# Transformer trunk with meta tokens, pooling mix, differential attention and gated feed-forward

A Trainium2 kernel in Tile, and a series of changes to it. Each change is traced through the code, then its result is given.

The kernel runs a residual stream of 272 tokens (256 sequence tokens, then 16 meta tokens) by 1024 channels through feed-forward blocks, a pooling mixer and attention, with channels on partitions in eight tiles `h[j]`. Most weights stream through six `raw` buffers, mainly on the SP queue, and are split into F32R high and low parts by the Activation and Vector engines, and `mm3` forms a product of such parts from three matmuls. `pool_mix` computes `z` per token block and the last 32 tokens of each group in `ze`, then applies `bands`, scaled by the per-token norm `r2`, to get `ys[j]`. The line `tc.manual_schedule(...)` keeps PE, Activation, DVE and SP each in the order in which the code writes them, while tile slots and tracked reads and writes order work between engines. PSUM banks come from the eight `bank` buffers of `ps` through most of the kernel.

## The inputs

The reference program's inputs, by name, type and shape:

~~~text
x: float32 [1, 256, 1024]
meta_tokens: float32 [16, 1024]
ffn_norm_pre: float32 [2, 2, 1024]
ffn_norm_post: float32 [2, 2, 1024]
ffn_w1: float32 [2, 2, 1024, 2816]
ffn_w3: float32 [2, 2, 1024, 2816]
ffn_w2: float32 [2, 2, 2816, 1024]
mix_norm_pre: float32 [2, 1024]
mix_norm_post: float32 [2, 1024]
pool_w: float32 [1, 4, 256, 256]
pool_b: float32 [1, 4, 256]
pool_scale: float32 [1, 1024]
attn_w_qkv: float32 [1, 1024, 3072]
attn_w_o: float32 [1, 1024, 1024]
attn_lambda_q1: float32 [1, 64]
attn_lambda_k1: float32 [1, 64]
attn_lambda_q2: float32 [1, 64]
attn_lambda_k2: float32 [1, 64]
attn_subln: float32 [1, 128]
~~~

## The kernel

This version passes the check below. Parts that the changes do not touch are left out, as marked.

~~~python
import math
from contextlib import ExitStack
import concourse.bass as bass
import concourse.tile as tile
from concourse import mybir
from concourse._compat import with_exitstack
from concourse.masks import make_identity
F32 = mybir.dt.float32
F32R = mybir.dt.float32r
AF = mybir.ActivationFunctionType
ALU = mybir.AluOpType
ENG = mybir.EngineType
PSUM = bass.MemoryType.PSUM
P = 128
D = 1024
NK = D // P
NMETA = 16
SEQ = 256
L = NMETA + SEQ
FF = 2816
NB = FF // P
H = 8
HD = 64
EPS = 1e-6
WINDOWS = (2, 4, 8, 16)
NEG = -3.0e38
LAMBDA_INIT = 0.8 - 0.6 * math.exp(-0.3)
UNIT = 1024
W2_CUT = (8, 7, 7)
RAW_BUFS = 6
WT_BUFS = 8
SLACK = 1
BETWEEN = 1
LAST_REFILL = (1, 0)
OUT_FIRST = 2
OUT_REFILL = (1, 1, 1, 1, 1)
OUT_HELD = 5
OUT_TABLE = 2
OUT_VECTOR = (2, 3)
EXACT = {L: 0, SEQ: 1}
FIRST_UNITS = 6
WARM_START = 8
UPLACE = 1
YORDER = (2, 0, 1, 3)
RMS_REFILL = (1, 1, 1)
SUM_REFILL = 0
AHEAD = (0, 3, 4, 4, 4)
O1 = (0, 1, 2, 3, 4, 5, 6, 7)
O3 = (3, 4, 0, 5, 1, 6, 2, 7)
OA = (4, 5, 0, 6, 1, 7, 2, 3)
ORDER = (O1, O3, OA, OA, OA)
WARM0 = 14
WARM2 = 1
EARLY = (0, 3)
BESIDE = (4, 1, 2, 5)
REFILL = (0, 0, 0, 0, 0, 0, 0, 2)
C_FPRE, C_FPOST, C_MPRE, C_MPOST, C_PB, C_PS, C_SUB, C_META = 0, 32, 64, 80, 96, 104, 112, 113
C_ALL = 120
class Weights:
    def __init__(self, nc, raw_pool, pool, units):
        self.nc, self.raw_pool, self.pool, self.units = nc, raw_pool, pool, units
        self.raws, self.parts, self.firsts = {}, {}, {}
        self.loaded = self.highs = self.done = self.used = self.made = self.taken = 0
    def _load(self):
        u = self.loaded
        src = self.units[u][0]
        n = self.units[u][1]
        self.raws[u] = self.raw_pool.tile([P, UNIT], F32, tag="raw", name="raw")
        self.nc.sync.dma_start(out=self.raws[u][:, :n], in_=src)
        self.loaded += 1
    def _first(self, k):
        cuts = sorted({6 * k, 6 * k + 6, 8 * ((6 * k + 5) // 8)} | ({3} if k == 0 else set()))
        cuts = [c for c in cuts if 6 * k <= c <= 6 * k + 6]
        return [(a // 8, slice(a % 8 * P, a % 8 * P + (b - a) * P)) for a, b in zip(cuts, cuts[1:])]
    def first_load(self, k, engines):
        for (u, at), engine in zip(self._first(k), engines):
            if u not in self.raws:
                self.raws[u] = self.raw_pool.tile([P, UNIT], F32, tag="raw", name="raw")
                self.loaded += 1
            engine.dma_start(out=self.raws[u][:, at], in_=self.units[u][0][:, at])
    def first_high(self, k):
        for u, at in self._first(k):
            if u == self.highs:
                hi = self.pool.tile([P, UNIT], F32R, tag="whi", name="whi", bufs=WT_BUFS + 1)
                self.parts[u] = self.firsts[u] = [hi, self.pool.tile([P, UNIT], F32R, tag="wlo", name="wlo")]
# ... lines 86 to 97 left out
    def load_ahead(self, upto=10 ** 9):
        while self.loaded < min(len(self.units), self.done + RAW_BUFS, upto):
            self._load()
    def _high(self):
# ... lines 102 to 107 left out
        hi = self.pool.tile([P, UNIT], F32R, tag="whi", name="whi", bufs=WT_BUFS + 1)
        self.nc.scalar.copy(out=hi[:, :n], in_=self.raws[u][:, :n])
        self.parts[u] = [hi, None]
    def split(self, count=1):
        while count and self.done < len(self.units):
# ... lines 113 to 117 left out
            lo = self.pool.tile([P, UNIT], F32R, tag="wlo", name="wlo")
# ... lines 119 to 121 left out
            self.made += 1
            count -= 1
            self.load_ahead()
    def take(self):
        u = self.used
        while u >= FIRST_UNITS and self.done <= u:
            self.split()
        self.used += 1
        self.taken += 1
        return self.parts.pop(u)
    def refill(self, limit=1, held=SLACK):
        self.split(max(0, min(limit, self.taken - held + WT_BUFS - self.made)))
class Banks:
    def __init__(self, pools):
        self.pools, self.at = pools, 0
    def __call__(self):
        self.at += 1
        return self.pools[(self.at - 1) % len(self.pools)].tile([P, 512], F32, tag="bank", name="bank")
@with_exitstack
def trunk(ctx, tc, ht, w13a, w13b, w2t, w2n, wqkva, wqkv, wo, wp, lamv, mask, band, gpost, out):
    nc = tc.nc
    ctx.enter_context(tc.manual_schedule(engines={ENG.PE, ENG.Activation, ENG.DVE, ENG.SP}))
    const = ctx.enter_context(tc.tile_pool(name="const", bufs=1))
    act = ctx.enter_context(tc.tile_pool(name="act", bufs=1))
    raw_pool = ctx.enter_context(tc.tile_pool(name="raw", bufs=RAW_BUFS))
    wt = ctx.enter_context(tc.tile_pool(name="wt", bufs=WT_BUFS))
    tmp = ctx.enter_context(tc.tile_pool(name="tmp", bufs=2))
    units = []
    early = ExitStack()
    bands = early.enter_context(tc.tile_pool(name="bands", bufs=1, side="right")).tile([P, 4, 176], F32, name="bands")
    wps = []
    def up_units(i, b):
        return [(w13b[i, b - 3, c], 1024) for c in range(2)]
    def ffn_units(i):
# ... lines 156 to 158 left out
        for j in range(NK):
            at = 0
            for m in W2_CUT:
                units.append((w2t[i, j, :, at * P:(at + m) * P], m * P))
                at += m
    ffn_units(0)
# ... lines 165 to 170 left out
    for b in range(3, NB):
        units.extend(up_units(3, b))
        units.append((w2n[b - 3], 1024))
    units.extend((w2n[b], 1024) for b in range(NB - 3, NB))
    w = Weights(nc, raw_pool, wt, units)
    hv = act.tile([P, C_ALL + NK * L], F32, name="h")
# ... lines 177 to 179 left out
    btall = act.tile([P, NK, L], F32, name="bt")
# ... lines 181 to 184 left out
    ones = const.tile([P, P], F32, name="ones")
    nc.gpsimd.memset(ones, -0.5 / D)
    ones_r = const.tile([P, P], F32R, name="ones_r")
    nc.vector.tensor_copy(ones_r, ones)
    ones_e = const.tile([P, P], F32, name="ones_e")
    nc.gpsimd.memset(ones_e, -0.5 / P)
    eps_c = const.tile([P, 1], F32, name="eps_c")
    nc.gpsimd.memset(eps_c, EPS)
    zero_c = const.tile([P, 1], F32, name="zero_c")
    nc.gpsimd.memset(zero_c, 0.0)
    ident = const.tile([P, P], F32, name="ident")
    make_identity(nc, ident)
    dummy = const.tile([P, 1], F32, name="dummy")
    nc.scalar.activation(out=dummy, in_=eps_c, func=AF.Abs_reciprocal_sqrt)
    half = const.tile([P, 32], F32, name="half")
    pbs = const.tile([P, NK], F32, name="pbs")
    psg = const.tile([P, NK], F32, name="psg")
    subg = const.tile([P, 1], F32, name="subg")
    pfirst = const.tile([P, 2 * NK], F32, name="pfirst")
    pbg = const.tile([P, NK], F32, name="pbg")
    def mm3(out_ap, a, b, start, stop):
        nc.tensor.matmul(out_ap, lhsT=a[0], rhs=b[0], start=start, stop=False)
        nc.tensor.matmul(out_ap, lhsT=a[1], rhs=b[0], start=False, stop=False)
        nc.tensor.matmul(out_ap, lhsT=a[0], rhs=b[1], start=False, stop=stop)
    def wcol(parts, c, n=P):
        return parts[0][:, c:c + n], parts[1][:, c:c + n]
    def xcol(x, lo, hi):
        return x[0][:, lo:hi], x[1][:, lo:hi]
    def warm(bank, operand, count, n=256):
        idle = bank()
        for _ in range(count):
            nc.tensor.matmul(idle[:, :n], lhsT=operand[:, 0:P], rhs=operand[:, 0:n], start=True, stop=True)
    def newton(out, y, s, n, off):
        t = tmp.tile([P, L], F32, tag="nt", name="nt", bufs=1)[:, :n]
        nc.vector.tensor_tensor(t, y, y, ALU.mult)
        nc.vector.scalar_tensor_tensor(t, s, off, t, ALU.add, ALU.mult)
        nc.vector.scalar_tensor_tensor(out, t, 1.5, y, ALU.add, ALU.mult)
    def rsqrt_table(s, n, eps, tag, width=L):
        y = tmp.tile([P, width], F32, tag=f"ny{tag}", name="ny", bufs=1)[:, :n]
        nc.scalar.activation(out=y, in_=s, func=AF.Abs_reciprocal_sqrt, scale=-2.0, bias=eps_c if eps else zero_c)
        return y
    def rsqrt(s, n, eps, tag, width=L, ahead=None):
        y = rsqrt_table(s, n, eps, tag, width)
        if ahead is not None:
            table(ahead, y[:, 0:1])
        newton(y, y, s, n, -0.5 * EPS if eps else 0.0)
        return y
    def table(func, src):
        nc.scalar.activation(out=dummy, in_=src, func=func)
    class Residual:
        def __init__(self, post, gcol, pairs=None):
            self.post, self.g, self.pairs = post, gcol, pairs
            self.t = self.sq = None
            self.n = post.n if post else L
            self.acc = None
            self.x = [None] * NK
            self.hi = [None] * NK
        def begin(self):
            n = self.n
            for j, (a, b) in enumerate(self.post.ab):
                t = tmp.tile([P, L], F32, tag="rt", name="rt")
# ... lines 246 to 253 left out
        def refine(self):
            n, post = self.n, self.post
            post.begin_refine()
            t = tmp.tile([P, L], F32, tag="rt", name="rt")
# ... lines 258 to 261 left out
        def part(self, j, low):
            if self.pairs:
                return self.pairs[j][:, low * self.n:(low + 1) * self.n]
            return act.tile([P, L], F32R, tag=f"x{'lo' if low else 'hi'}{j}", name="x")
        def product(self, j):
            n = self.n
            t = tmp.tile([P, L], F32, tag="rt", name="rt")
            nc.vector.tensor_tensor(t[:, :n], self.post.bt[j][:, :n], self.post.r[:, :n], ALU.mult)
            self.t = t
        def tile(self, j, after=None):
            if self.t is None:
                self.product(j)
            n, g = self.n, vt[:, self.g + j:self.g + j + 1]
            hj = h[j][:, :n]
            nc.vector.tensor_tensor(hj, hj, self.t[:, :n], ALU.add)
            if self.post.r is None:
                self.post.finish()
            hi = self.hi[j]
            if hi is None:
                hi = self.part(j, 0)
                nc.scalar.mul(out=hi[:, :n], in_=hj, mul=g)
            sq = tmp.tile([P, L], F32, tag="rsq", name="rsq", bufs=3)
            nc.scalar.activation(out=sq[:, :n], in_=hj, func=AF.Square)
            self.t = None
            if after is not None:
                self.product(after)
            self.flush()
            self.sq = sq
            lo = self.part(j, 1)
            nc.vector.scalar_tensor_tensor(lo[:, :n], hj, g, hi[:, :n].bitcast(F32), ALU.mult, ALU.subtract)
            if after is None:
                self.flush()
            self.x[j] = (hi, lo)
        def flush(self):
# ... lines 296 to 299 left out
            acc = tmp.tile([P, L], F32, tag="acc", name="acc")
            nc.vector.tensor_tensor(acc[:, :n], self.acc[:, :n], sq[:, :n], ALU.add)
            self.acc = acc
    class Start(Residual):
        def begin(self):
            pass
        def tile(self, j, after=None):
            hi = act.tile([P, L], F32R, tag=f"xhi{j}", name="xhi")
            lo = act.tile([P, L], F32R, tag=f"xlo{j}", name="xlo")
            g = vt[:, self.g + j:self.g + j + 1]
            nc.scalar.mul(out=hi, in_=h[j], mul=g)
            w.first_high(j)
            nc.vector.scalar_tensor_tensor(lo, h[j], g, hi.bitcast(F32), ALU.mult, ALU.subtract)
            w.first_low(j)
            sq = tmp.tile([P, L], F32, tag="rsq", name="rsq", bufs=3)
            nc.scalar.activation(out=sq, in_=h[j], func=AF.Square)
            self.sq = sq
            self.x[j] = (hi, lo)
            self.flush()
            if j == 1:
                nc.vector.tensor_scalar(half, vt[:, C_FPOST:C_FPOST + 32], 0.5, None, ALU.mult)
    class Post:
        def __init__(self, n, gains, next_gain, ahead):
            self.n, self.gains, self.next, self.ahead, self.acc = n, gains, next_gain, ahead, None
            self.r = None
            self.near, self.nears = False, []
            self.ab = []
            self.bt = [None] * NK
            self.sq = [None] * NK
        def first(self, j, beside=False):
            if j >= self.ahead:
                return
            self.old(j, beside)
            n, g = self.n, vt[:, self.next + j:self.next + j + 1]
            b = act.tile([P, L], F32, tag=f"xhi{j}", name="b")
            if beside:
                nc.vector.tensor_scalar(b[:, :n], self.bt[j][:, :n], g, None, ALU.mult)
            else:
                nc.scalar.mul(out=b[:, :n], in_=self.bt[j][:, :n], mul=g)
            self.ab[j][1] = b
        def old(self, j, beside=False):
            n, g = self.n, vt[:, self.next + j:self.next + j + 1]
            a = act.tile([P, L], F32, tag=f"xlo{j}", name="a")
            if beside:
                nc.gpsimd.tensor_scalar(a[:, :n], h[j][:, :n], g, None, ALU.mult)
            else:
                nc.scalar.mul(out=a[:, :n], in_=h[j][:, :n], mul=g)
            self.ab.append([a, None])
        def new(self, j, y, gain, bias):
            b = act.tile([P, L], F32, tag=f"xhi{j}", name="b")
            nc.scalar.activation(out=b[:, :self.n], in_=y, func=AF.Identity, scale=gain, bias=bias)
            self.ab[j][1] = b
        def scaled(self, j, y, bias=None, vector=False):
            self.bt[j] = btall[:, j, :]
            o, g = self.bt[j][:, :self.n], self.gains[:, j:j + 1]
            if bias is None and vector:
                nc.vector.tensor_scalar(o, y, g, None, ALU.mult)
            elif bias is None:
                nc.scalar.mul(out=o, in_=y, mul=g)
            elif vector:
                nc.vector.tensor_scalar(o, y, g, bias, ALU.mult, ALU.add)
            else:
                nc.scalar.activation(out=o, in_=y, func=AF.Identity, scale=g, bias=bias)
        def squared(self, j, y, scale=1.0, bias=0.0, add=True):
            n = self.n
            sq = tmp.tile([P, L], F32, tag="sq", name="sq", bufs=3)
            nc.scalar.activation(out=sq[:, :n], in_=y, func=AF.Square, scale=scale, bias=bias)
            self.sq[j] = sq
            if add and j < NK - 1:
                self.add(j)
        def add(self, j):
            n, sq = self.n, self.sq[j]
            if self.acc is None:
                self.acc = sq
            else:
                acc = tmp.tile([P, L], F32, tag="pacc", name="pacc")
                nc.vector.tensor_tensor(acc[:, :n], self.acc[:, :n], sq[:, :n], ALU.add)
                self.acc = acc
        def rms(self, bank, eps, refill=0, apart=1):
            n = self.n
            s = bank()
            nc.tensor.matmul(s[:, :n], lhsT=ones, rhs=self.acc[:, :n], start=True, stop=False)
            for j in range(NK - apart, NK):
                nc.tensor.matmul(s[:, :n], lhsT=ones, rhs=self.sq[j][:, :n], start=False, stop=j == NK - 1)
            self.s, self.off = s[:, :n], -0.5 * EPS if eps else 0.0
            w.refill(refill, held=0)
            self.y = rsqrt_table(self.s, n, eps, "r1")
        def near_square(self, j, y):
            sq = tmp.tile([P, L], F32R, tag="rsq", name="sqr", bufs=3)
            nc.scalar.activation(out=sq[:, :self.n], in_=y, func=AF.Square)
            self.nears.append((j, sq))
        def rms_near(self, bank, eps=False):
            n = self.n
            self.near, self.eps = True, eps
            s = bank()
            nc.tensor.matmul(s[:, :n], lhsT=ones, rhs=self.acc[:, :n], start=True, stop=False)
            for j, sq in self.nears:
                nc.tensor.matmul(s[:, :n], lhsT=ones_r, rhs=sq[:, :n], start=False, stop=j == NK - 1)
            self.s, self.off = s[:, :n], -0.5 * EPS if eps else 0.0
            self.y = rsqrt_table(self.s, n, eps, "r1")
            w.refill(1, held=0)
        def exact(self):
            n = self.n
            nc.tensor.matmul(self.s, lhsT=ones, rhs=self.acc[:, :n], start=True, stop=True)
            self.y = rsqrt_table(self.s, n, self.eps, "r1e")
        def begin_refine(self):
            self.c = tmp.tile([P, L], F32, tag="nt", name="nt", bufs=1)[:, :self.n]
            nc.scalar.activation(out=self.c, in_=self.y, func=AF.Square)
        def slope(self):
            nc.vector.scalar_tensor_tensor(self.c, self.s, self.off, self.c, ALU.add, ALU.mult)
        def finish(self):
            self.r = tmp.tile([P, L], F32, tag="r1", name="r1", bufs=1)
            nc.vector.scalar_tensor_tensor(self.r[:, :self.n], self.c, 1.5, self.y, ALU.add, ALU.mult)
    def first_blocks(res, us, spans, sums, refill, order):
        taken = []
        def go(k, pairs, start=False, stop=False):
            while len(taken) <= (6 * k + 5) // 8:
                taken.append(w.take())
            for a, x in pairs:
                for q, n in enumerate(spans):
# ... lines 420 to 431 left out
        for i, k in enumerate(order):
            last = i == NK - 1
            res.tile(k, None if last else order[i + 1])
# ... lines 435 to 443 left out
            left = 6 if last else 6 * min(order[i + 1:]) // 8
            w.refill(refill[i], held=max(SLACK, len(taken) - left))
    class Gate:
        def __init__(self, n, r2, pool, per_block):
            self.n, self.r2, self.pool, self.per_block, self.paired = n, r2, pool, per_block, False
            self.parts = {}
        def scale(self, u1):
            a = tmp.tile([P, L], F32, tag="ua", name="ua", bufs=3)
            nc.vector.tensor_tensor(a[:, :self.n], self.sum(u1), self.r2[:, :self.n], ALU.mult)
            return a
        def sum(self, u):
            n = self.n
            if not self.paired:
                return u[:, :n]
            t = tmp.tile([P, L], F32, tag="nt", name="us", bufs=1)[:, :n]
            nc.vector.tensor_reduce(t, u[:, :2 * n].rearrange("p (a b) -> p b a", a=2), mybir.AxisListType.X, ALU.add)
            return t
        def silu(self, a):
            self.s = a
            nc.scalar.activation(out=a[:, :self.n], in_=a[:, :self.n], func=AF.Silu)
            return a
        def product(self, b, s, u3):
# ... lines 466 to 468 left out
            hi = self.pool.tile([P, n], F32R, tag="ghi" + name, name="ghi", bufs=bufs)
            lo = self.pool.tile([P, n], F32R, tag="glo" + name, name="glo", bufs=bufs)
# ... lines 471 to 473 left out
        def low(self):
            lo, s, hi = self.left
            nc.vector.tensor_tensor(lo, s[:, :self.n], hi.bitcast(F32), ALU.subtract)
        def group(self, us):
            ss = [self.silu(self.scale(us[2 * b])) for b in range(3)]
            left = []
            for b in range(3):
                self.product(b, ss[b], us[2 * b + 1])
                left.append(self.left)
            w.refill(1)
            for self.left in left:
                self.low()
            w.refill(1)
    def ffn(i, res, ps, post):
        n = L
        def bank():
            return ps.tile([P, 512], F32, tag="bank", name="bank")
        with tc.tile_pool(name=f"ffn{i}", bufs=1, reuse_waits="tile") as gp:
            us = [bank() for _ in range(6)]
            s2 = bank()
            first_blocks(res, us, [n] * 6,
                         lambda: nc.tensor.matmul(s2[:, :n], lhsT=ones, rhs=res.acc, start=True, stop=True),
                         REFILL, ORDER[i])
            r2 = rsqrt(s2[:, :n], n, True, "r2", ahead=AF.Silu)
            post.acc = tmp.tile([P, L], F32, tag="pacc", name="pacc")
# ... lines 499 to 501 left out
            for b in range(3, NB):
                u1, u3 = bank(), bank()
                for c, u in enumerate((u1, u3)):
# ... lines 505 to 507 left out
                    if c == 0:
                        s = gate.silu(gate.scale(u1))
                        w.refill(2)
                    else:
                        gate.product(b, s, u3)
                        w.refill(1)
                        gate.low()
            table(AF.Abs_reciprocal_sqrt, gate.s[:, 0:1])
            for j in range(NK):
# ... lines 517 to 520 left out
                for q, m in enumerate(W2_CUT):
                    parts = w.take()
                    for o in range(m):
                        if near:
                            a, x = wcol(parts, o * P), gate.parts[b]
                            nc.tensor.matmul(y[:, :n], lhsT=a[0], rhs=x[0], start=b == 0, stop=False)
                            nc.tensor.matmul(y[:, :n], lhsT=a[1], rhs=x[0], start=False, stop=b == NB - 1)
                            left.append((a[0], x[1]))
                        else:
                            mm3(y[:, :n], wcol(parts, o * P), gate.parts[b], b == 0, b == NB - 1)
                        b += 1
                    if j < NK - 1 or q == 0:
                        w.refill(2)
                if near:
                    post.near_square(j, y[:, :n])
# ... lines 536 to 539 left out
                post.squared(j, y[:, :n])
                if j < NK - 1:
                    post.scaled(j, y[:, :n])
                    post.first(j)
                if i == 0 and j in (2, 3, 4, 5):
                    for q in (2 * j - 4, 2 * j - 3):
                        wps.append(act.tile([P, 256], F32, tag=f"xhi{q}", name="wp"))
                        nc.sync.dma_start(out=wps[q], in_=wp[q // 4][:, (q % 4) * 256:(q % 4 + 1) * 256])
                        nc.gpsimd.tensor_scalar(wps[q], wps[q], vt[:, C_MPRE + q:C_MPRE + q + 1], None, ALU.mult)
                if i == 0 and j == 1:
                    nc.sync.dma_start(out=bands, in_=band)
            if not post.near:
                post.rms(bank, False, RMS_REFILL[i])
            post.scaled(NK - 1, y[:, :n])
    def pool_mix(old, ps, post):
        def bank():
            return ps.tile([P, 512], F32, tag="bank", name="bank")
# ... lines 557 to 560 left out
        idle = bank()
        warm(lambda: idle, ones, WARM0, P)
        def inner(j):
            g = j // 2
            for ti, (t0, t1) in enumerate(tok):
                nc.tensor.matmul(z[g // 2][ti][:, (g % 2) * 256:(g % 2 + 1) * 256],
                                 lhsT=h[j][:, t0:t1], rhs=wps[j], start=j % 2 == 0, stop=j % 2 == 1)
        def inner_ends():
            for j in (0, 2, 4, 6, 1, 3, 5, 7):
                g = slice(j // 2 * 32, j // 2 * 32 + 32)
                nc.tensor.matmul(ze[g, 0:256], lhsT=h[j][:, L - 32:L], rhs=wps[j], start=j % 2 == 0, stop=j % 2 == 1)
        with tc.tile_pool(name="poolw", bufs=1, reuse_waits="tile") as pw:
            sq = pw.tile([P, NK, L], F32, name="psq")
            zs = [pw.tile([P, D], F32, name=f"zs{ti}", tag=f"zs{ti}") for ti in range(2)]
            ys = []
            old.begin_refine()
            t = pw.tile([P, 2, L], F32, tag="pt", name="pt", bufs=3)
            each = [P, 2, L]
            nc.vector.tensor_tensor(t, btall[:, 0:2], old.y.unsqueeze(1).to_broadcast(each), ALU.mult)
            old.slope()
            nc.vector.scalar_tensor_tensor(t, old.c.unsqueeze(1).to_broadcast(each), 1.5, t, ALU.add, ALU.mult)
            nc.vector.tensor_tensor(hall[:, 0:2], hall[:, 0:2], t, ALU.add)
            old.finish()
            acc = pw.tile([P, 2, L], F32, name="pacc2")
            more = {}
            def product(lo):
                more[lo] = pw.tile([P, 2, L], F32, tag="pt", name="pt", bufs=3)
                nc.vector.tensor_tensor(more[lo], btall[:, lo:lo + 2], old.r.unsqueeze(1).to_broadcast(each), ALU.mult)
            def total(lo):
                nc.vector.tensor_tensor(hall[:, lo:lo + 2], hall[:, lo:lo + 2], more[lo], ALU.add)
            product(2)
            total(2)
            product(4)
            product(6)
            total(4)
            total(6)
            for lo in (0, 2, 4, 6):
                nc.scalar.activation(out=sq[:, lo:lo + 2], in_=hall[:, lo:lo + 2], func=AF.Square)
                if lo == 2:
                    post.old(0)
                    post.old(1)
            for j in range(NK):
                inner(j)
            nc.scalar.copy(out=zs[0][:, 0:512], in_=z[0][0])
            nc.scalar.copy(out=zs[1][:, 0:512], in_=z[0][1])
            nc.vector.tensor_tensor(acc, sq[:, 0:2], sq[:, 2:4], ALU.add)
            nc.vector.tensor_tensor(acc, acc, sq[:, 4:6], ALU.add)
            nc.vector.tensor_tensor(acc, acc, sq[:, 6:8], ALU.add)
            nc.vector.tensor_tensor(acc[:, 0], acc[:, 0], acc[:, 1], ALU.add)
            for ti, (t0, t1) in enumerate(tok):
                nc.tensor.matmul(sums[:, ti:ti + 1], lhsT=acc[:, 0, t0:t1], rhs=ones[:, 0:1], start=True, stop=True)
            for g in range(4):
                nc.tensor.matmul(sums[g * 32:g * 32 + 32, 2:3], lhsT=acc[:, 0, L - 32:L], rhs=ones[:, 0:1],
                                 start=True, stop=True)
            inner_ends()
# ... lines 616 to 618 left out
            zse = pw.tile([P, 256], F32, name="zse")
            sb = pw.tile([P, 4, 176 + P], F32, name="sb")
            rest = slice(1, 4)
            nc.vector.tensor_scalar(sb[:, 0, 176:], bands[:, 0, 0:P], r2[:, 1:2], None, ALU.mult)
            nc.scalar.mul(out=sb[:, 0, 0:P + NMETA], in_=bands[:, 0, 0:P + NMETA], mul=r2[:, 0:1])
            nc.gpsimd.tensor_scalar(sb[:, 0, P + NMETA:176], bands[:, 0, P + NMETA:], r2[:, 2:3], None, ALU.mult)
            nc.scalar.copy(out=zse, in_=ze[:, 0:256])
            for j in range(2, post.ahead):
                post.old(j)
            nc.vector.tensor_scalar(sb[:, rest, 176:], bands[:, rest, 0:P], r2[:, 1:2], None, ALU.mult)
            nc.vector.tensor_scalar(sb[:, rest, 0:P + NMETA], bands[:, rest, 0:P + NMETA], r2[:, 0:1], None, ALU.mult)
            nc.gpsimd.tensor_scalar(sb[:, rest, P + NMETA:176], bands[:, rest, P + NMETA:], r2[:, 2:3], None, ALU.mult)
            def pooled(j):
                y = bank()
                ys.append(y)
                g = j // 2
                c = slice(j * P, (j + 1) * P)
                nc.tensor.matmul(y[:, P:SEQ], lhsT=zs[1][:, c], rhs=sb[:, g, 176:], start=True, stop=True)
                nc.tensor.matmul(y[:, 0:P + NMETA], lhsT=zs[0][:, c], rhs=sb[:, g, 0:P + NMETA],
                                 start=False, stop=True, skip_group_check=True)
            def pooled_ends(j):
                ends = ys[j].rearrange("p (a b) -> p a b", b=SEQ)[:, :, 0:NMETA]
                nc.tensor.matmul(ends, lhsT=zse[:, j % 2 * P:(j % 2 + 1) * P],
                                 rhs=sb[:, j // 2, P + NMETA:176].rearrange("p (a b) -> p a b", b=NMETA),
                                 start=False, stop=True, skip_group_check=True)
                post.squared(j, ys[j][:, :L], vt[:, C_PS + j:C_PS + j + 1], pbs[:, j:j + 1], add=False)
                if 0 < j < NK - 1:
                    post.add(j - 1)
            def scaled(j, vector=False):
                post.scaled(j, ys[j][:, :L], pbg[:, j:j + 1], vector)
            def first(j):
                post.new(j, ys[j][:, :L], pfirst[:, j:j + 1], pfirst[:, NK + j:NK + j + 1])
            pooled(0)
            for j in range(NK):
# ... lines 653 to 657 left out
                if j == 0:
                    first(0)
                if j in EARLY:
                    scaled(j, True)
            s = bank()
            warm(lambda: s, ones, WARM2, P)
            for j in range(1, post.ahead):
                first(j)
            for j in BESIDE:
                scaled(j, True)
            post.rms(lambda: s, True, apart=2)
            for j in range(NK):
                if j not in EARLY + BESIDE:
                    scaled(j)
    def attention(res, ap, mask_t, nlam, lam, bank_of):
        lam_t, lp, ls = lam
        def bank():
            return bank_of[0]()
        o_parts = [None] * H
        st = {}
        def evac_q(hh, q):
            qf = ap.tile([P, SEQ], F32, tag="qf", name="qf", bufs=3)
            nc.vector.tensor_tensor(qf, q[:, :SEQ], st["r2"][:, :SEQ], ALU.mult)
            st[hh] = {"q": qf}
        def evac_k(hh, k):
            kf = ap.tile([P, L], F32, tag="kf", name="kf", bufs=3)
            nc.vector.tensor_tensor(kf[:, NMETA:], k[:, :SEQ], st["r2"][:, :SEQ], ALU.mult)
            nc.vector.tensor_tensor(kf[:, :NMETA], k[:, SEQ:L], st["r2"][:, SEQ:L], ALU.mult)
            st[hh]["k"] = kf
        def evac_v(hh, v):
            vf = ap.tile([P, L], F32, tag="vf", name="vf", bufs=3)
            nc.scalar.copy(out=vf[:, NMETA:], in_=v[:, :SEQ])
            nc.scalar.copy(out=vf[:, :NMETA], in_=v[:, SEQ:L])
            st[hh]["v"] = vf
        def scores(hh):
            qf, kf = st[hh]["q"], st[hh]["k"]
            out_s = []
            for c in range(2):
# ... lines 696 to 698 left out
                nc.tensor.matmul(b[:, 144:144 + L], lhsT=qf[rows, P:], rhs=kf[rows, :], start=True, stop=True)
                out_s.append(b)
            return out_s
        def vtrans(hh):
            vf = st[hh]["v"]
            b = bank()
            for i, at in enumerate((NMETA, NMETA + P, 0)):
                nc.tensor.transpose(b[:, i * P:(i + 1) * P], vf[:, at:at + P], ident)
            vh = ap.tile([P, 3 * P], F32, tag="vh", name="vh", bufs=3)
# ... lines 708 to 711 left out
        def softmax_max(hh, sb):
            mx = ap.tile([P, 4], F32, tag="mx", name="mx")
            es = []
            for c in range(2):
                for i, (s, m, n) in enumerate(((sb[c][:, 0:144], mask_t[:, 128:L], 144), (sb[c][:, 144:144 + L], mask_t, L))):
                    t = ap.tile([P, n], F32, tag=f"sc{c}{i}", name="sc")
                    nc.vector.tensor_tensor_reduce(out=t, in0=s, in1=m, scale=1.0, scalar=NEG, op0=ALU.add, op1=ALU.max,
                                                   accum_out=mx[:, 2 * c + i:2 * c + i + 1])
                    es.append(t)
            nc.vector.tensor_scalar(mx, mx, -(HD ** -0.5), None, ALU.mult)
            st[hh]["es"] = (es, mx)
        def softmax_exp(hh):
            es, mx = st[hh]["es"]
            sm = ap.tile([P, 4], F32, tag="sm", name="sm")
# ... lines 726 to 729 left out
        def softmax_mix(hh):
# ... lines 731 to 735 left out
            for i, n in ((0, 144), (1, L)):
                a = ap.tile([P, n], F32, tag=f"a{i}", name="a", bufs=3)
                nc.vector.scalar_tensor_tensor(a, es[i], sm[:, i:i + 1], es[2 + i], ALU.mult, ALU.add)
                at.append(a)
            st[hh]["a"] = at
        def atrans(hh):
# ... lines 742 to 748 left out
            at = ap.tile([P, 3 * P], F32, tag="at", name="at")
            am = ap.tile([P, 2 * P], F32, tag="am", name="am")
# ... lines 751 to 753 left out
        def mix(hh):
# ... lines 755 to 760 left out
            sq = ap.tile([P, SEQ], F32, tag="osq", name="osq")
            nc.scalar.activation(out=sq, in_=o[:, :SEQ], func=AF.Square)
            st[hh]["o"] = (o, sq)
        def norm(hh):
# ... lines 765 to 768 left out
            y = ap.tile([P, SEQ], F32, tag="oy", name="oy")
# ... lines 770 to 772 left out
        def scale_o(hh):
# ... lines 774 to 777 left out
            of = ap.tile([P, SEQ], F32, tag="of", name="of")
            nc.vector.scalar_tensor_tensor(of, o[:, :SEQ], subg, y, ALU.mult, ALU.mult)
            st[hh]["of"] = of
        def split_o(hh):
            of = st[hh]["of"]
            hi = ap.tile([P, SEQ], F32R, tag=f"ohi{hh}", name="ohi", bufs=1)
            lo = ap.tile([P, SEQ], F32R, tag=f"olo{hh}", name="olo", bufs=1)
            nc.scalar.copy(out=hi, in_=of)
            nc.vector.tensor_tensor(lo, of, hi.bitcast(F32), ALU.subtract)
            o_parts[hh] = (hi, lo)
# ... lines 788 to 790 left out
        def sums():
            nc.vector.memset(s2[:, 300:303], 0.0)
            nc.tensor.matmul(s2[:, :L], lhsT=ones, rhs=res.acc, start=True, stop=True)
            for ti, m in enumerate((P, P, NMETA)):
                nc.tensor.matmul(s2[:m, 300 + ti:301 + ti], lhsT=res.acc[:, ti * P:ti * P + m], rhs=ones[:, 0:1],
                                 start=True, stop=True)
# ... lines 797 to 886 left out
        def heads(j, lo, hi):
            for hh in range(lo, hi):
                mm3(ys[j][:, :n], wcol(parts[j], hh * P), o_parts[hh], hh == 0, hh == H - 1)
# ... lines 890 to 906 left out
        def whole(j):
            heads(j, 7, 8)
            post.squared(j, ys[j][:, :n])
            post.scaled(j, ys[j][:, :n], vector=j in OUT_VECTOR)
            post.first(j, beside=True)
            w.refill(OUT_REFILL[j], held=max(0, 3 - j) + SLACK)
        def highs(j):
            for hh in range(H):
                a, x = wcol(parts[j], hh * P), o_parts[hh]
                nc.tensor.matmul(ys[j][:, :n], lhsT=a[0], rhs=x[0], start=hh == 0, stop=False)
                nc.tensor.matmul(ys[j][:, :n], lhsT=a[1], rhs=x[0], start=False, stop=hh == H - 1)
            post.near_square(j, ys[j][:, :n])
        def lows(j):
            for hh in range(H):
                nc.tensor.matmul(ys[j][:, :n], lhsT=parts[j][0][:, hh * P:(hh + 1) * P], rhs=o_parts[hh][1],
                                 start=False, stop=hh == H - 1, skip_group_check=True)
            post.squared(j, ys[j][:, :n], add=False)
            post.scaled(j, ys[j][:, :n])
# ... lines 925 to 942 left out
    def last_ffn(res, fp, ubank, ybank, epsb):
# ... lines 944 to 946 left out
        def sums():
            nc.tensor.matmul(s2[:, :n], lhsT=ones, rhs=res.acc[:, :n], start=True, stop=True)
            for t in range(2):
                nc.tensor.matmul(s2[:, 300 + t:301 + t], lhsT=res.acc[:, t * P:(t + 1) * P], rhs=ones[:, 0:1],
                                 start=True, stop=True)
# ... lines 952 to 958 left out
        gp = fp.tile([P, D], F32, name="gp")
        nc.sync.dma_start(out=gp, in_=gpost)
        hn = [fp.tile([P, D], F32, name=f"hn{t}", tag=f"hn{t}") for t in range(2)]
        def down(b):
            parts = w.take()
            g = gs.pop(b)
            for t in range(2):
                for d in range(2):
                    mm3(ys[t][d], xcol(g, t * P, (t + 1) * P), wcol(parts, d * 512, 512), b == 0, b == NB - 1)
        for b in range(3, NB):
            u1, u3 = ubank(), ubank()
            for c, u in enumerate((u1, u3)):
# ... lines 971 to 979 left out
                else:
                    gate.product(b, s, u3)
                    w.refill(1)
                    gate.low()
            if b == 3:
                ys = [[ybank(), ybank()] for _ in range(2)]
            down(b - 3)
            w.refill(1)
            if b in (8, 10, 12, 14):
                t, d = divmod((b - 8) // 2, 2)
# ... lines 990 to 995 left out
        for t in range(2):
            ms = fp.tile([P, 2], F32, tag="ms", name="ms", bufs=2)
            yg = fp.tile([P, D], F32, tag="yg", name="yg", bufs=2)
            junk = fp.tile([P, 512], F32, tag="junk", name="junk", bufs=1)
            o = fp.tile([P, D], F32, tag="o", name="o", bufs=2)
            for d in range(2):
# ... lines 1002 to 1005 left out
                if d == 0:
                    part = fp.tile([P, 1], F32, tag="part", name="part", bufs=2)
                    nc.vector.tensor_tensor(part, ms[:, 0:1], epsb[:, t:t + 1], ALU.add)
                else:
                    v = fp.tile([P, 1], F32, tag="v", name="v", bufs=2)
                    r = fp.tile([P, 1], F32, tag="r", name="r", bufs=2)
                    q = fp.tile([P, 1], F32, tag="q", name="q", bufs=2)
# ... lines 1013 to 1022 left out
    with tc.tile_pool(name="ps", bufs=8, space=PSUM) as ps:
        warm(lambda: ps.tile([P, 512], F32, tag="bank", name="bank"), ones, WARM_START, P)
# ... lines 1025 to 1031 left out
        nc.vector.tensor_scalar(subg, vt[:, C_SUB:C_SUB + 1], 1.0 - LAMBDA_INIT, None, ALU.mult)
        old, post = post, Post(L, psg, C_FPRE + 8, AHEAD[1])
        pool_mix(old, ps, post)
        early.close()
        res = Residual(post, C_FPRE + 8)
# ... lines 1037 to 1044 left out
        ap = late.enter_context(tc.tile_pool(name="attn", bufs=2, reuse_waits="tile"))
        mask_t = ap.tile([P, L], F32, name="mask_t", bufs=1)
        nc.sync.dma_start(out=mask_t, in_=mask)
        lam_t = ap.tile([P, 4, HD], F32, name="lam_t", bufs=1)
        nc.sync.dma_start(out=lam_t, in_=lamv)
        lp = ap.tile([P, 2, HD], F32, name="lp", bufs=1)
        ls = ap.tile([P, 2], F32, name="ls", bufs=1)
        nlam = ap.tile([P, 1], F32, name="nlam", bufs=1)
        bank_of = [lambda: ps.tile([P, 512], F32, tag="bank", name="bank")]
        o_parts, steps = attention(res, ap, mask_t, nlam, (lam_t, lp, ls), bank_of)
    with ExitStack() as stack:
        pools = [stack.enter_context(tc.tile_pool(name=f"bank{i}", bufs=4 if i == UPLACE else 1, space=PSUM,
# ... lines 1057 to 1062 left out
        with tc.tile_pool(name="ffn3", bufs=1, reuse_waits="tile") as fp:
            epsb = fp.tile([P, 56], F32, name="epsb")[:, 0:2]
            pairs = [fp.tile([P, 2 * SEQ], F32R, name=f"xp{j}", tag=f"xp{j}") for j in range(NK)]
            last_ffn(Residual(post, C_FPRE + 24, pairs), fp, ubank, ybank, epsb)
def _layout(x, meta_tokens, ffn_norm_pre, ffn_norm_post, ffn_w1, ffn_w3, ffn_w2, mix_norm_pre, mix_norm_post,
            pool_w, pool_b, pool_scale, attn_w_qkv, attn_w_o, attn_lambda_q1, attn_lambda_k1, attn_lambda_q2,
            attn_lambda_k2, attn_subln):
    import numpy as np
    c = np.ascontiguousarray
    def cols(a):
        return np.asarray(a).reshape(-1, P).T
    def first(a):
        n = a.shape[0]
        a = a.transpose(0, 2, 1, 3, 4).reshape(n, P, 6, 8 * P)
        return c(a.transpose(0, 2, 1, 3))
    h0 = np.concatenate([np.asarray(x)[0], np.asarray(meta_tokens)], axis=0)
    vec = np.zeros((P, C_ALL), np.float32)
    packed = [cols(a) for a in (ffn_norm_pre, ffn_norm_post, mix_norm_pre, mix_norm_post, pool_b, pool_scale, attn_subln)]
    vec[:, :C_META + 1] = np.concatenate(packed + [np.arange(P)[:, None] < NMETA], axis=1)
    r = {"ht": c(np.concatenate([vec, h0.T.reshape(NK, P, L).transpose(1, 0, 2).reshape(P, NK * L)], axis=1))}
    both = np.stack([np.asarray(ffn_w1), np.asarray(ffn_w3)], axis=2)
    both = both.reshape(4, 2, NK, P, NB, P).transpose(0, 2, 3, 4, 1, 5)
    r["w13a"] = first(both[:, :, :, :3].reshape(4, NK, P, 6, P))
    r["w13b"] = c(both[:, :, :, 3:].transpose(0, 3, 4, 2, 1, 5)).reshape(4, NB - 3, 2, P, NK * P)
    w2 = np.asarray(ffn_w2)
    r["w2t"] = c(w2.reshape(4, NB, P, NK, P)[:3].transpose(0, 3, 2, 1, 4)).reshape(3, NK, P, NB * P)
    r["w2n"] = c(w2.reshape(4, NB, P, D)[3])
    qkv = np.asarray(attn_w_qkv)[0].reshape(NK, P, 3, H, P)
    r["wqkva"] = first(qkv[:, :, :, :2].transpose(0, 1, 3, 2, 4).reshape(1, NK, P, 6, P))[0]
    r["wqkv"] = c(qkv[:, :, :, 2:].transpose(3, 2, 1, 0, 4)).reshape(H - 2, 3, P, NK * P)
    r["wo"] = c(np.asarray(attn_w_o)[0].reshape(H, P, NK, P).transpose(2, 1, 0, 3)).reshape(NK, P, H * P)
    r["wp"] = c(np.asarray(pool_w)[0].reshape(2, 2, 2, P, 256).transpose(0, 3, 1, 2, 4)).reshape(2, P, 1024)
    lam = np.concatenate([np.asarray(a) for a in (attn_lambda_q1, attn_lambda_k1, attn_lambda_q2, attn_lambda_k2)], axis=0)
    r["lamv"] = c(np.broadcast_to(lam[None], (P, 4, HD)))
    q = np.arange(P)[:, None]
    key = np.arange(L)[None, :]
    r["mask"] = np.where(key <= q + 144, 0.0, NEG).astype(np.float32)
    win = np.array(WINDOWS)[None, :, None]
    d = np.arange(P + NMETA)[None, None, :] - np.arange(P)[:, None, None]
    inside = np.where((d >= 0) & (d < win), 1.0 / win, 0.0) - (d == 0)
    t = np.arange(2 * NMETA)
    d = np.concatenate([t[NMETA:], t[:NMETA]])[None, None, :] - t[:NMETA, None, None]
    count = np.minimum(np.concatenate([t[NMETA:], t[:NMETA]]) + 1, win)
    each = np.where((d >= 0) & (d < win), 1.0 / count, 0.0) - (d == 0)
    ends = np.zeros((P, 4, 2 * NMETA))
    for g in range(4):
        ends[g * 32 + NMETA:g * 32 + 32, g] = each[:, g]
    r["band"] = c(np.concatenate([inside, ends], axis=2).astype(np.float32))
    r["gpost"] = c(np.broadcast_to(np.asarray(ffn_norm_post)[1, 1][None], (P, D)))
    return r
def kernel(**inputs):
    import numpy as _np
    import concourse.bacc as _bacc
# ... lines 1116 to 1120 left out
    for name, a in laid.items():
        arrays[f"in_{name}"] = a
        args.append(nc.dram_tensor(f"in_{name}", a.shape, mybir.dt.from_np(a.dtype), kind="ExternalInput").ap())
    args.append(nc.dram_tensor("out_0", (2, P, D), F32, kind="ExternalOutput").ap())
# ... lines 1125 to 1130 left out
~~~

## The check

Each version is built for the chip and then run in the instruction-level simulator with its race detector on. The run must end, and the outputs must be finite and agree with the reference within bounds. A version can fail by a data race (a PSUM bank conflict among them), a semaphore race, a deadlock, NaN or inf, wrong values, a read of memory that it has not written, or a refusal by the build. The simulator fills memory that was never written with NaN and refuses most reads of bytes that still belong to an earlier tile. Tile gives a tile its slot at its first write; tiles of one tag take their slots in the order in which the code first writes them, while other ready work may be reordered; a deadlock over slots is found when the kernel is built.

## Change 1, to the kernel above

~~~diff
--- before.py
+++ after.py
@@ -50,9 +50,9 @@
 OA = (4, 5, 0, 6, 1, 7, 2, 3)
 ORDER = (O1, O3, OA, OA, OA)
 WARM0 = 14
-WARM2 = 1
-EARLY = (0, 3)
-BESIDE = (4, 1, 2, 5)
+WARM2 = 3
+EARLY = (0, 3, 4)
+BESIDE = (1, 2, 5)
 REFILL = (0, 0, 0, 0, 0, 0, 0, 2)
 C_FPRE, C_FPOST, C_MPRE, C_MPOST, C_PB, C_PS, C_SUB, C_META = 0, 32, 64, 80, 96, 104, 112, 113
 C_ALL = 120
@@ -375,12 +375,11 @@
                 acc = tmp.tile([P, L], F32, tag="pacc", name="pacc")
                 nc.vector.tensor_tensor(acc[:, :n], self.acc[:, :n], sq[:, :n], ALU.add)
                 self.acc = acc
-        def rms(self, bank, eps, refill=0, apart=1):
+        def rms(self, bank, eps, refill=0):
             n = self.n
             s = bank()
             nc.tensor.matmul(s[:, :n], lhsT=ones, rhs=self.acc[:, :n], start=True, stop=False)
-            for j in range(NK - apart, NK):
-                nc.tensor.matmul(s[:, :n], lhsT=ones, rhs=self.sq[j][:, :n], start=False, stop=j == NK - 1)
+            nc.tensor.matmul(s[:, :n], lhsT=ones, rhs=self.sq[NK - 1][:, :n], start=False, stop=True)
             self.s, self.off = s[:, :n], -0.5 * EPS if eps else 0.0
             w.refill(refill, held=0)
             self.y = rsqrt_table(self.s, n, eps, "r1")
@@ -543,7 +542,7 @@
                     post.first(j)
                 if i == 0 and j in (2, 3, 4, 5):
                     for q in (2 * j - 4, 2 * j - 3):
-                        wps.append(act.tile([P, 256], F32, tag=f"xhi{q}", name="wp"))
+                        wps.append(act.tile([P, 256], F32, tag=f"xlo{q}", name="wp"))
                         nc.sync.dma_start(out=wps[q], in_=wp[q // 4][:, (q % 4) * 256:(q % 4 + 1) * 256])
                         nc.gpsimd.tensor_scalar(wps[q], wps[q], vt[:, C_MPRE + q:C_MPRE + q + 1], None, ALU.mult)
                 if i == 0 and j == 1:
@@ -596,11 +595,10 @@
             total(6)
             for lo in (0, 2, 4, 6):
                 nc.scalar.activation(out=sq[:, lo:lo + 2], in_=hall[:, lo:lo + 2], func=AF.Square)
-                if lo == 2:
-                    post.old(0)
-                    post.old(1)
             for j in range(NK):
                 inner(j)
+            for j in range(2):
+                post.old(j)
             nc.scalar.copy(out=zs[0][:, 0:512], in_=z[0][0])
             nc.scalar.copy(out=zs[1][:, 0:512], in_=z[0][1])
             nc.vector.tensor_tensor(acc, sq[:, 0:2], sq[:, 2:4], ALU.add)
@@ -642,7 +640,7 @@
                                  rhs=sb[:, j // 2, P + NMETA:176].rearrange("p (a b) -> p a b", b=NMETA),
                                  start=False, stop=True, skip_group_check=True)
                 post.squared(j, ys[j][:, :L], vt[:, C_PS + j:C_PS + j + 1], pbs[:, j:j + 1], add=False)
-                if 0 < j < NK - 1:
+                if j:
                     post.add(j - 1)
             def scaled(j, vector=False):
                 post.scaled(j, ys[j][:, :L], pbg[:, j:j + 1], vector)
@@ -665,7 +663,7 @@
                 first(j)
             for j in BESIDE:
                 scaled(j, True)
-            post.rms(lambda: s, True, apart=2)
+            post.rms(lambda: s, True)
             for j in range(NK):
                 if j not in EARLY + BESIDE:
                     scaled(j)
~~~

The change moves `wps` from the `xhi` tags to the `xlo` tags, issues `post.old(0)` and `post.old(1)` after the `inner` loop, folds one more square into `post.acc` instead of using `apart`, and retunes `WARM2`, `EARLY` and `BESIDE`. Two things are to be checked: whether `post.old` can obtain its `xlo` slots without blocking work that `inner_ends` needs, and whether `rms` counts each `sq[j]` exactly once.

`wps[0]` to `wps[7]` hold the only slots of `xlo0` to `xlo7` (`act` has `bufs=1`), and `inner_ends()` on PE reads them last. `post.old(0)` writes its `xlo0` tile with `nc.scalar.mul`, now behind all four Squares. In front of `inner_ends`, PE has the `inner` matmuls, fed by DVE's `hall` updates, and the `sums` matmuls, fed by `acc`, which needs those four Squares. The `zs` copies held up behind `post.old(0)` would empty `z` banks, but four `z` banks, `ze`, `sums`, `idle` and `old.s` are at most eight, and `ps` has eight. So `inner_ends` runs, and `post.old(0)` and `post.old(1)` get their slots after it.

`pooled_ends(j)` calls `post.add(j - 1)` for j = 1 to 7, so `post.acc` holds squares 0 to 6. `rms` multiplies `ones` by `post.acc` with `start=True`, then by `self.sq[NK - 1]`, square 7. In `ffn`, `squared` adds 0 to 6 itself. Each square counts once.

`EARLY + BESIDE` still names 0 to 5, and the closing loop scales 6 and 7. The extra `warm` matmuls in `s` are overwritten by `rms`.

Verdict: it passes the check.

Result: the version passed the check.

## Change 2, to the kernel above

~~~diff
--- before.py
+++ after.py
@@ -543,7 +543,7 @@
                     post.first(j)
                 if i == 0 and j in (2, 3, 4, 5):
                     for q in (2 * j - 4, 2 * j - 3):
-                        wps.append(act.tile([P, 256], F32, tag=f"xhi{q}", name="wp"))
+                        wps.append(act.tile([P, 256], F32, tag=f"xlo{q}", name="wp"))
                         nc.sync.dma_start(out=wps[q], in_=wp[q // 4][:, (q % 4) * 256:(q % 4 + 1) * 256])
                         nc.gpsimd.tensor_scalar(wps[q], wps[q], vt[:, C_MPRE + q:C_MPRE + q + 1], None, ALU.mult)
                 if i == 0 and j == 1:
~~~

The change allocates the eight `wps` tiles under the tags `xlo0` to `xlo7` instead of `xhi0` to `xhi7`. Two things are to be checked: whether `post.old(0)` and `post.old(1)`, issued between the Square activations, can obtain their `xlo` slots without holding up what the last readers of `wps` wait for, and whether the earlier `xlo` tiles of `ffn` are released before the `wps` loads.

`act` has `bufs=1`, so `wps[0]` owns the only slot of `xlo0` until its last reader, the matmul in `inner_ends()`, has run. `post.old(0)` asks for a tile of tag `xlo0`, first written by `nc.scalar.mul`. It is issued at `lo == 2`, after two Squares and in front of those for `lo` 4 and 6. `tc.manual_schedule` keeps the Activation engine in that order, so both later Squares stand behind it.

The circle closes from there. DVE's `acc` needs `sq[:, 4:6]` and `sq[:, 6:8]`, which those Squares write. The `sums` matmuls read `acc` and precede `inner_ends` on PE. `inner_ends` therefore never runs, `wps[0]` is never released, and `post.old(0)` never gets its slot. Weight loads stall too: the six `raw` slots are emptied by splits, whose Activation copies queue behind `post.old(0)`.

The second place is no obstacle. The `wps` loads sit in the down loop, whose `mm3` calls read `gate.parts[b]`; the up projections that use the earlier `xlo` tiles come before it. The build finds a deadlock.

Verdict: it deadlocks.

Result: the version deadlocked.

~~~text
DeadlockException: Deadlock detected!
Tile raw_3012 (needed by I-3013, InstDMACopy from kernel.py::69) is waiting for a slot of tag 'raw' (without tag= or offset=, a tile's tag is its name) of pool 'raw' (bufs=6); all of that tag's slots are held by raw_2368, raw_2410, raw_2437, raw_2464, raw_2500, raw_2553.
Tile a_2613 (needed by I-2614, InstActivation from kernel.py::346) is waiting for a slot of tag 'xlo0' of pool 'act' (bufs=1); all of that tag's slots are held by wp_2087.
If the tiles on a line above must be live at the same time, raise bufs= for their tag or give some of them another tag.
  line 1125, in kernel: with _tile.TileContext(nc) as tc:
~~~

## Change 3, on top of change 1

~~~diff
--- before.py
+++ after.py
@@ -1101,10 +1101,8 @@
     t = np.arange(2 * NMETA)
     d = np.concatenate([t[NMETA:], t[:NMETA]])[None, None, :] - t[:NMETA, None, None]
     count = np.minimum(np.concatenate([t[NMETA:], t[:NMETA]]) + 1, win)
-    each = np.where((d >= 0) & (d < win), 1.0 / count, 0.0) - (d == 0)
     ends = np.zeros((P, 4, 2 * NMETA))
-    for g in range(4):
-        ends[g * 32 + NMETA:g * 32 + 32, g] = each[:, g]
+    ends[P - NMETA:] = np.where((d >= 0) & (d < win), 1.0 / count, 0.0) - (d == 0)
     r["band"] = c(np.concatenate([inside, ends], axis=2).astype(np.float32))
     r["gpost"] = c(np.broadcast_to(np.asarray(ffn_norm_post)[1, 1][None], (P, D)))
     return r
~~~

The change fills only the last `NMETA` partitions of `ends` in `_layout`, for all four groups at once, in place of one block of 16 rows per group in each 32-partition quadrant. Two things are to be checked: whether the nonzero rows of `ends` meet each group's own tokens in `zse`, and whether the `r2[:, 2:3]` scale on those rows belongs to the tokens they multiply.

`inner_ends` writes group `j // 2` into its own 32 partitions of `ze`, from `h[j][:, L - 32:L]`, tokens 240 to 271. Row 32g + r is token 240 + r, so the 16 meta tokens of groups 0 to 3 lie at partitions 16–31, 48–63, 80–95 and 112–127. `pooled_ends(j)` contracts all 128 partitions of `zse` with `sb[:, j // 2, P + NMETA:176]`, so only the nonzero rows of `ends` pick the group.

After the diff these rows are 112 to 127 for every group. For j = 0 to 5 the matmul adds group 3's meta products to the columns named by `ends`, 0 to 15 and 256 to 271, and leaves out the group's own. Only j = 6 and 7 are right.

The scale is not at fault. `sums[g * 32:g * 32 + 32, 2:3]` holds the same 32 tokens in each quadrant, so row 112 + k carries token 256 + k, the token it multiplies. Meta tokens, and the first sequence tokens that a group's window reaches, thus take another group's data in channels 0 to 767, and the output values are wrong.

Verdict: it gives wrong values.

Result: the version gave wrong values.

~~~text
output 0 (1, 256, 1024): relative error 4.193e-01 (under 2e-2 is asked for); farthest at (0, 2, 201): 19.63703727722168 for -3.5404555797576904
~~~

## Change 4, to the kernel above

~~~diff
--- before.py
+++ after.py
@@ -665,7 +665,7 @@
                 first(j)
             for j in BESIDE:
                 scaled(j, True)
-            post.rms(lambda: s, True, apart=2)
+            post.rms(lambda: s, True)
             for j in range(NK):
                 if j not in EARLY + BESIDE:
                     scaled(j)
@@ -1103,10 +1103,8 @@
     t = np.arange(2 * NMETA)
     d = np.concatenate([t[NMETA:], t[:NMETA]])[None, None, :] - t[:NMETA, None, None]
     count = np.minimum(np.concatenate([t[NMETA:], t[:NMETA]]) + 1, win)
-    each = np.where((d >= 0) & (d < win), 1.0 / count, 0.0) - (d == 0)
     ends = np.zeros((P, 4, 2 * NMETA))
-    for g in range(4):
-        ends[g * 32 + NMETA:g * 32 + 32, g] = each[:, g]
+    ends[P - NMETA:] = np.where((d >= 0) & (d < win), 1.0 / count, 0.0) - (d == 0)
     r["band"] = c(np.concatenate([inside, ends], axis=2).astype(np.float32))
     r["gpost"] = c(np.broadcast_to(np.asarray(ffn_norm_post)[1, 1][None], (P, D)))
     return r
~~~

The change calls `post.rms` in `pool_mix` with its default `apart`, and fills `ends` in `_layout` only on the last `NMETA` partitions for all four groups. Two things are to be checked: whether every `sq[j]` reaches the sum in `s` exactly once, through `post.acc` or its own matmul, and whether the nonzero rows of `ends` match the partitions where `inner_ends` leaves each group's tokens in `ze`.

In `pooled_ends`, `if 0 < j < NK - 1` calls `post.add(j - 1)` for j = 1 to 6, so `post.acc` holds squares 0 to 5. With the default `apart=1`, the loop `for j in range(NK - apart, NK)` runs only for j = 7. Square 6, channels 768 to 895, enters neither way: seven of eight squares reach `s`, and the norm scale comes out too large for every token.

`inner_ends` stores group g's last 32 tokens at partitions 32g to 32g + 31 of `ze`, its meta tokens in the upper 16: 16–31, 48–63, 80–95 and 112–127. `pooled_ends` contracts all 128 partitions, and the nonzero rows of `ends` alone select the group. After the diff these are 112 to 127 for all four, so j = 0 to 5 add group 3's meta products to columns 0 to 15 and 256 to 271 of `ys[j]`.

This fault is met first: `ys` is spoiled before its squares are taken and before `rms` forms `s`. It puts a foreign group's data into the first sequence tokens that a group's window reaches, and the short sum then misscales every token. The values are wrong.

Verdict: it gives wrong values.

Result: the version gave wrong values.

~~~text
output 0 (1, 256, 1024): relative error 4.400e-01 (under 2e-2 is asked for); farthest at (0, 2, 201): 20.561758041381836 for -3.5404555797576904
~~~
